# A change to a kernel

A Trainium2 kernel in raw Bass. Each change is traced through the code before it is run; then its result is given, and at the end why.

## The inputs

From the reference program:

~~~python
D_MODEL = 1024
BATCH = 1
SEQ = 256
DEPTH = 1
HEAD_DIM = 64
DIL_GROUPS = ((128, 1), (512, 4), (2048, 16))
A_HEADS_PER_GROUP = 4
A_HEADS = A_HEADS_PER_GROUP * len(DIL_GROUPS)
A_OUT = A_HEADS_PER_GROUP * HEAD_DIM
B_HEADS = 4
B_V_DIM = 2 * HEAD_DIM
B_OUT = B_HEADS * B_V_DIM
C_HEADS = 4
C_OUT = C_HEADS * HEAD_DIM
IDX_HEADS = 8
IDX_DIM = 64
TOPK_MAX = 256
D_FF = 2816
NUM_BUCKETS = 32
MAX_DISTANCE = 2048
BIAS_HEADS = A_HEADS + B_HEADS + C_HEADS
Q_BLOCK = 128
RMS_EPS = 1e-6
A_QKV_COLS = 3 * A_HEADS * HEAD_DIM
B_QK_COLS = 4 * B_HEADS * HEAD_DIM
B_V_COLS = B_HEADS * B_V_DIM
C_COLS = C_HEADS * HEAD_DIM + 2 * HEAD_DIM
IDX_COLS = IDX_HEADS * IDX_DIM + IDX_DIM + IDX_HEADS
GATE_COLS = 3 * D_MODEL
N_IN = A_QKV_COLS + B_QK_COLS + B_V_COLS + C_COLS + IDX_COLS + GATE_COLS
CTX_LEN = 256
GRID_W = 64
HY_WIDTH = 512
HY_BANDS = 16
HY_EMB = 2 * HY_BANDS + 1
HY_FILTER_ORDER = 64
HY_DECAY_TARGET = 1e-2
HY_DECAY_SHORT = 0.3
HY_DECAY_LONG = 1.5
def setup_inputs(seed=0):
    out = dict(first_inputs(seed))
    for name, value in second_inputs(seed + 1).items():
        if name != "x":
            out[name + "_2"] = value
    return out
def setup_inputs(seed=0):
    import zlib
    import numpy as np
    out = dict(_drawn_inputs(seed))
    spreads = {}
    factors = {'diff_lambda': 3.464,
     'hy_conv_b_2': 3.187,
     'hy_ffn_b1_2': 4.201,
     'hy_ffn_b2_2': 2.736,
     'hy_freq_2': 7.518,
     'rw_ln_b_2': 7.163}
    for name, (base, spread) in spreads.items():
        noise = np.random.default_rng([zlib.crc32(name.encode()), seed]).standard_normal(out[name].shape)
        drawn = base * np.exp(spread * noise) if base else spread * noise
        out[name] = jnp.asarray(drawn.astype(out[name].dtype))
    for name, factor in factors.items():
        out[name] = (out[name] * factor).astype(out[name].dtype)
    return out
~~~

## The kernel

This version passes the check below. Parts that the changes do not touch are left out, as marked.

~~~python
import math
from contextlib import ExitStack
import concourse.bass as bass
import numpy as np
from concourse import mybir
P = 128
T = 256
TT = T // P
D = 1024
KC = D // P
D_FF = 2816
FC = D_FF // P
# ... lines 13 to 25 left out
RW_WIDTH = 512
# ... lines 27 to 195 left out
        self.nc, self.g, self.S, self.src, self.xn, self.j = nc, g, S, src, xn, j
# ... lines 197 to 243 left out
        self.nc, self.g, self.S, self.src, self.gain, self.pair, self.first = nc, g, S, src, gain, pair, first
# ... lines 245 to 258 left out
        nc, g, S = self.nc, self.g, self.S
# ... lines 260 to 272 left out
        nc, g, S = self.nc, self.g, self.S
# ... lines 274 to 287 left out
        S = Sems(nc, ctx, "setup")
# ... lines 289 to 295 left out
        block = ctx.enter_context(nc.Block(no_gpsimd_drain=True))
# ... lines 297 to 309 left out
        def _(act):
            put_rows(act, VEC_A, VEC_A_ROWS, ROW_A, 0)
            for j, n in enumerate(("hy_freq_2", "hy_ffn_b1_2", "hy_ffn_b2_2")):
                act.dma_start(rows[HY64_ROW + j:HY64_ROW + j + 1, 0, 0:HD], I[n]).then_inc(S["rows"], 16)
                act.dma_start(rows[HY64_ROW + j:HY64_ROW + j + 1, 0, HD:P], I[n]).then_inc(S["rows"], 16)
            act.dma_start(wide[0:8], I["mod_b_2"][0:1, 3 * D:5 * D].rearrange("l (r n) -> (l r) n", n=T)).then_inc(S["rows"], 16)
            act.dma_start(wide[8:12], I["norm2_pre_2"].rearrange("l (r n) -> (l r) n", n=T)).then_inc(S["rows"], 16)
            act.dma_start(buckets[:, 0:BIAS_HEADS], I["rel_bias"]).then_inc(S["buckets"], 16)
            act.dma_start(buckets[:, BIAS_HEADS:], I["k_onehot"]).then_inc(S["buckets"], 16)
            act.dma_start(dmask[:], I["k_dmask"]).then_inc(S["buckets"], 16)
            act.dma_start(lamv[:, 0:256], I["diff_lambda"].rearrange("l a b -> l (a b)").to_broadcast([P, 256])
                          ).then_inc(S["lam"], 16)
            act.wait_ge(S["lamsum"], 1)
            nc.scalar.activation(lamv[:, 258:260], lamv[:, 256:258], ACT.Exp).then_inc(S["lamexp"], 1)
        @block.sync
        def _(sp):
            sp.dma_start(g.ident[:], I["k_ident"]).then_inc(S["ident"], 16)
            put_rows(sp, VEC_B, VEC_B_ROWS, ROW_B, 1)
            sp.dma_start(g.x[:], I["x"].rearrange("b (t p) d -> p (b t) d", p=P)).then_inc(S["x"], 16)
            load_tiles(g, sp, 2)
            load_tiles(g, sp, R)
            sp.dma_start(g.causal[:], I["k_causal"]).then_inc(g.bias_stored, 16)
            sp.wait_ge(S["x"], 16)
            sp.wait_ge(S["dbias"], 1)
            sp.dma_start(g.bias_dram, dbias[:]).then_inc(g.bias_stored, 16)
        @block.tensor
        def _(pe):
            pe.wait_ge(S["ident"], 16)
            pe.wait_ge(S["rows"], n_rows)
            nc.tensor.transpose(g.ps[:, 0, 0:NA], rows[0:NA, 0, :], g.ident[0:NA, 0:NA])
            for h in range(2):
                nc.tensor.transpose(g.ps[:, 3, 12 * h:12 * h + 12], paired(wide[:])[:, 0, h], g.ident[0:12, 0:12])
            nc.tensor.transpose(g.ps[:, 1, 0:NB], rows[0:NB, 1, :], g.ident[0:NB, 0:NB]).then_inc(S["cols"], 1)
            pe.wait_ge(S["buckets"], 48)
            nc.tensor.matmul(g.ps[0:BIAS_HEADS, 2, 0:DIST], buckets[:, 0:BIAS_HEADS], buckets[:, BIAS_HEADS:],
                             start=True, stop=True).then_inc(S["bias_ps"], 1)
        @block.vector
        def _(dve):
            ch = Chain(dve, S["dve"])
            nc.vector.memset(g.ones[:], 1.0)
            dve.wait_ge(S["cols"], 1)
            nc.vector.tensor_copy(g.va[:, 0:NA], g.ps[:, 0, 0:NA])
            nc.vector.tensor_copy(g.vb[:, 0:NB], g.ps[:, 1, 0:NB])
            nc.vector.tensor_copy(g.pairs[:].rearrange("p h r -> p (h r)"), g.ps[:, 3, 0:24])
            dve.wait_ge(S["bias_ps"], 1)
            dve.wait_ge(S["buckets"], 48)
            nc.vector.tensor_tensor(dbias[:], g.ps[0:BIAS_HEADS, 2, 0:DIST], dmask[:], ALU.add).then_inc(S["dbias"], 1)
            dve.wait_ge(S["lam"], 16)
            pair = lamv[:, 0:256].rearrange("p (a b e) -> p a b e", a=2, b=2)
            ch(nc.vector.tensor_tensor(pair[:, :, 0, :], pair[:, :, 0, :], pair[:, :, 1, :], ALU.mult))
            nc.vector.tensor_reduce(lamv[:, 256:258], pair[:, :, 0, :], AX_X, ALU.add).then_inc(S["lamsum"], 1)
            dve.wait_ge(S["lamexp"], 1)
            ch(nc.vector.tensor_tensor(lamv[:, 260:261], lamv[:, 258:259], lamv[:, 259:260], ALU.subtract))
            ch(nc.vector.tensor_scalar(g.lam[:], lamv[:, 260:261], LAM_INIT, None, ALU.add))
LATE = 8
def ffn_phase(nc, g, name, gain_row, beside=None):
    with ExitStack() as ctx:
        S = Sems(nc, ctx, name)
        side = beside(S, ctx, name) if beside else None
        late = [ctx.enter_context(nc.sbuf_tensor(f"{name}_late_{part}", [P, LATE, T], F32R)) for part in ("hi", "lo")]
# ... lines 370 to 380 left out
        block = ctx.enter_context(nc.Block(no_gpsimd_drain=True))
        def both(x):
            return x.rearrange("p (f t) -> p f t", f=2)
        def hidden(m):
            f = 2 * m
            return [x[:, f:f + 2] for x in early] if f < FC - LATE else [x[:, f - FC + LATE:f - FC + LATE + 2] for x in late]
# ... lines 387 to 389 left out
        def _(sp):
            if side:
                side.start_loads(sp)
                for k in range(2 * pairs):
                    load_tiles(g, sp, first + k + R + 1)
                    side.load(sp, k)
                side.load_context(sp)
            load_tiles(g, sp, down0 + pairs + R)
# ... lines 398 to 444 left out
        def _(act):
            entry.act(act)
            if side:
                side.act_start(act)
            def gate(k):
                if side:
                    side.act(act, k) if k < 2 * pairs else side.act_down(act, k - 2 * pairs)
                if k >= 2 * pairs or k % 2:
                    return
                m = k // 2
                act.wait_ge(S["scaled"], m + 1)
                nc.scalar.activation(silu[:, m % 2], silu[:, m % 2], ACT.Silu).then_inc(S["silu"], 1)
            with_splits(lambda i: split_hi(nc, g, act, i) if i >= first + 2 else None, tiles, gate)
        @block.gpsimd
        def _(pool):
            if side:
                side.pool_start(pool)
            pool.wait_ge(S["rstd_copied"], 1)
            for m in range(pairs):
                if side and m == 5:
                    side.pool(pool)
                pool.wait_ge(S["silu"], m + 1)
                nc.gpsimd.tensor_tensor(both(silu[:, m % 2]), both(silu[:, m % 2]), per_token(rstd), ALU.mult).then_inc(S["weighed"], 1)
            if side:
                side.normed.pool(pool)
# ... lines 470 to 506 left out
        self.nc, self.g, self.S, self.pr, self.parts, self.i0, self.n = nc, g, S, pr, parts, i0, n
# ... lines 508 to 555 left out
        S = Sems(nc, ctx, "mix")
# ... lines 557 to 570 left out
            def _(sp):
                load_tiles(g, sp, in0 + n_in + R)
            @block.tensor
            def _(pe):
                entry.pe(pe)
                for k in range(n_in):
                    if k >= 4:
                        pe.wait_ge(S1["copied"], k - 3)
                    column_product(nc, g, pe, in0 + k, ps[:, k % 4, :], entry if k == 0 else None)
# ... lines 580 to 584 left out
            def _(act):
                entry.act(act)
                act.wait_ge(S1["rstd"], 1)
                def copy(k):
                    wait_used(g, act, in0 + k)
                    dst, src = copy_out(k)
                    for t in range(TT):
                        ins = nc.scalar.activation(dst[:, t], src[:, t], ACT.Copy, scale=g.ss[:, 6 + t:7 + t])
                    ins.then_inc(S1["copied"], 1)
                with_splits(lambda i: split_hi(nc, g, act, i) if i >= in0 + 2 else None, tiles, copy)
            @block.vector
            def _(dve):
                entry.dve(dve)
                for i in tiles[2:]:
                    split_lo(nc, g, dve, i)
# ... lines 600 to 603 left out
        S = Sems(nc, ctx, "att")
# ... lines 605 to 620 left out
            def _(sp):
                skew = bass.AP(tensor=g.bias_dram.tensor, offset=0, ap=[[1, P], [DIST, BIAS_HEADS], [1, T]])
                sp.wait_ge(g.bias_stored, 32)
                sp.dma_start(g.bias[:], skew).then_inc(S1["skewed"], 16)
                sp.dma_start(flip[:], g.I["k_flip"]).then_inc(S1["skewed"], 16)
                load_tiles(g, sp, gate0 + 2 + R)
# ... lines 627 to 666 left out
            def _(pool):
                gates.lo(pool, 0)
                gates.lo(pool, 1)
                pool.wait_ge(S1["inverse"], 1)
                for n in (1, 3, 5):
                    nc.gpsimd.tensor_tensor(*scaled(n), ALU.mult).then_inc(S1["unit1"], 1)
                    if n == 1:
                        gates.lo(pool, 2)
                        gates.lo(pool, 3)
                for w in range(4, 10):
                    gates.lo(pool, w)
# ... lines 678 to 746 left out
        S = Sems(nc, ctx, "idx")
# ... lines 748 to 752 left out
        block = ctx.enter_context(nc.Block(no_gpsimd_drain=True))
        pairs = [(t, m) for t in range(TT) for m in range(IDX_HEADS // 2)]
        @block.sync
        def _(sp):
            load_tiles(g, sp, gates.i0 + 3 + R)
        @block.gpsimd
        def _(pool):
            for w in range(10, 14):
                gates.lo(pool, w)
        @block.tensor
        def _(pe):
            for i, (t, m) in enumerate(pairs):
                nk = causal_keys(t)[0]
                if i >= 2:
                    pe.wait_ge(S["relu"], i - 1)
                for u in range(2):
                    lo = HD * u
                    mm = nc.tensor.matmul(ps[:, 2 * (i % 2) + u, 0:nk], qt[lo:lo + HD, QI + m, P * t:P * t + P],
                                          qt[lo:lo + HD, QI + 4, 0:nk], start=True, stop=True)
                mm.then_inc(S["raw"], 1)
                if i in (1, 2, 5, 7):
                    gates.pe(pe, {1: 8, 2: 9, 5: 10, 7: 11}[i])
        @block.scalar
        def _(act):
            gates.copy_out(act, 1)
            for i, (t, m) in enumerate(pairs):
                nk = causal_keys(t)[0]
                if i in (3, 4, 7):
                    gates.hi(act, {3: 10, 4: 11, 7: 12}[i])
                act.wait_ge(S["raw"], i + 1)
                if i >= 2:
                    act.wait_ge(S["added"], 2 * (i - 1))
                b = 2 * (i % 2)
                nc.scalar.activation(relu[:, i % 2, :, 0:nk], ps[:, b:b + 2, 0:nk], ACT.Relu, scale=HD ** -0.5).then_inc(S["relu"], 1)
            gates.hi(act, 13)
# ... lines 788 to 828 left out
        S = Sems(nc, ctx, "sm")
# ... lines 830 to 840 left out
        block = ctx.enter_context(nc.Block(no_gpsimd_drain=True))
# ... lines 842 to 863 left out
        def _(sp):
            load_tiles(g, sp, gates.i0 + gates.n + R)
        @block.gpsimd
        def _(pool):
            for w in range(14, 4 * gates.n):
                gates.lo(pool, w)
# ... lines 870 to 1061 left out
def turn_rows(nc, g, pe, S, src, dst_name, n, bank0=0):
# ... lines 1063 to 1076 left out
def turned_hi(nc, g, act, S, pair, dst_name, n, bank0=0):
# ... lines 1078 to 1080 left out
def turned_lo(nc, g, dve, S, pair, dst_name, n, bank0=0):
# ... lines 1082 to 1088 left out
        S = Sems(nc, ctx, "mo")
# ... lines 1090 to 1099 left out
        block = ctx.enter_context(nc.Block(no_gpsimd_drain=True))
# ... lines 1101 to 1113 left out
        def _(sp):
            load_tiles(g, sp, out0 + 4 + R)
# ... lines 1116 to 1155 left out
        def _(pool):
            for t in range(TT):
                pool.wait_ge(S["gated"], 3 + t)
                nc.gpsimd.tensor_tensor(y[:, t], y[:, t], tmp[:, t], ALU.add).then_inc(S["y_ac"], 1)
# ... lines 1160 to 1288 left out
def allocate(nc, ctx, g):
# ... lines 1290 to 1300 left out
    g.hi_done, g.tiles_split, g.split_used, g.direct_used, g.mod_copied, g.mod_stored = (
        ctx.enter_context(nc.semaphore(n)) for n in ("hi_done", "tiles_split", "split_used", "direct_used", "mod_copied", "mod_stored"))
    g.mod_row = nc.alloc_sbuf_tensor_at("mod_row", [P, T], F32, offset=SPLIT_BASE + 8 * H * WT - 4 * T)
# ... lines 1304 to 1321 left out
def first_block(nc, g, I, ctx, dump=None):
# ... lines 1323 to 1358 left out
PAIRS = 4
# ... lines 1360 to 1369 left out
def second_stream(st, I):
    st.columns("w_state", I["w_in_2"][0], HY_COLS + STATE_LO, HY_COLS + STATE_HI)
    late = LateModulation.stages
    for m in late[0:2]:
# ... lines 1374 to 1376 left out
    for m in late[2:4]:
# ... lines 1378 to 1386 left out
class Modulation:
# ... lines 1388 to 1392 left out
        self.nc, self.g, self.I, self.S, self.ps = nc, g, I, S, g.ps
        n, self.of, self.step_of = 0, {}, {}
# ... lines 1395 to 1413 left out
        I, S = self.I, self.S
# ... lines 1415 to 1429 left out
    def store_sums(self, sp, i):
        sp.wait_ge(self.S["mod_rows"], i + 1)
        for r in range(2):
            sp.dma_start(self.sums_dram[:, r, 256 * i:256 * i + 256], self.rows[r:97 + r:32, i % 2, :]
                         ).then_inc(self.S[f"mod_stored{i % 2}"], 16)
    def load_sums(self, sp):
        S = self.S
        for i in range(2):
            sp.wait_ge(S[f"mod_stored{i}"], 16 * self.n_tiles)
# ... lines 1439 to 1451 left out
        S, ps, mm_, fz = self.S, self.ps, self.nc.tensor.matmul, self.fz
# ... lines 1453 to 1541 left out
        S, nc, g = self.S, self.nc, self.g
# ... lines 1543 to 1546 left out
    def act(self, act, k):
        S, nc = self.S, self.nc
        for i in self.of.get(k, ()):
            act.wait_ge(S["mod_used"], i + 1)
            if i >= 2:
                act.wait_ge(S[f"mod_stored{i % 2}"], 32 * (i // 2))
# ... lines 1553 to 1568 left out
        S, tt = self.S, self.nc.gpsimd.tensor_tensor
# ... lines 1570 to 1578 left out
        S, g, ps, v, arg, k2 = self.S, self.g, self.ps, self.nc.vector, self.arg, self.k2
# ... lines 1580 to 1609 left out
            v.tensor_tensor(g.hs[:, j], ps[:, 7, :], self.inorm[:], ALU.mult).then_inc(S["spectrum"], 1)
        if k == 15:
            dve.wait_ge(S["sides"], 1)
    def dve_end(self, dve, ch):
        S, g, v = self.S, self.g, self.nc.vector
        dve.wait_ge(S["mod_turned"], 1)
        m3 = g.mod[:, 0:4 * KC].rearrange("p (m r) -> p m r", r=2)
        v.tensor_tensor(m3, self.ps[:, 0, 0:4 * KC].rearrange("p (r m) -> p m r", r=2),
                        col(g, "mod_b_2", 0, 2 * KC).unsqueeze(2).to_broadcast([P, 2 * KC, 2]), ALU.add).then_inc(S["mod_read"], 1)
        dve.wait_ge(S["mod_read"], 1)
        for j, (m, r, norm) in enumerate(((1, 0, "norm1_pre_2"), (1, 1, "norm1_pre_2"))):
            ch.add(v.scalar_tensor_tensor(g.scale[:, j, :], m3[:, KC * m:KC * m + KC, r], 1.0, col(g, norm, 0, KC), ALU.add, ALU.mult))
        for j, (m, r) in enumerate(((0, 0), (0, 1))):
            ch.add(v.tensor_copy(g.shift[:, j, :], m3[:, KC * m:KC * m + KC, r]))
        v.tensor_scalar(g.ika[:], col(g, "rw_k_a_2", 0, PAIRS), -1.0, 1.0, ALU.mult, ALU.add)
        ch(v.scalar_tensor_tensor(g.own[:], col(g, "rw_mu_2", 0, RWC), -1.0, col(g, "rw_mu_2", RWC, RWC), ALU.mult, ALU.subtract))
        ch(v.tensor_scalar(g.own[:], g.own[:], 1.0, None, ALU.add))
class LateModulation:
    stages = (2, 3, 4, 5)
    def __init__(self, nc, g, m, bank):
        self.nc, self.g, self.m, self.n = nc, g, m, self.stages.index(m)
        self.out, self.first = g.ps[:, bank, 0:T], g.stream.first[f"mod_{m}"]
    def pe_step(self, pe, k):
        nc, g = self.nc, self.g
        for a in range(4):
            if k == 0:
                wait_tile(g, pe, self.first + a)
            mm = nc.tensor.matmul(self.out[32 * a:32 * a + 1], g.csil[:, k:k + 1], tile3(g, self.first + a, KC)[:, k, :],
                                  start=k == 0, stop=k == KC - 1)
            if k == KC - 1:
# ... lines 1640 to 1653 stand in the diff
def feature_product(g, nc, pe, S, i0, n_chunks, x, banks=4, after={}):
    for n in range(n_chunks):
        i, s = i0 + n // 2, P * (n % 2)
        if n % 2 == 0:
            w = split_pair(g, pe, i, KC)
        if n >= banks:
            pe.wait_ge(S["fcopied"], n - banks + 1)
        for k in range(KC):
            mm = product3(nc, g.ps[:, n % banks, 0:T], [y[:, k, s:s + P] for y in w], [y[:, k, :] for y in x],
                          k == 0, k == KC - 1)
        if n % 2 or n == n_chunks - 1:
            mm.then_inc(g.split_used, 1)
        else:
            mm.then_inc(S["even_chunk"], 1)
        if n in after:
            after[n](pe)
def wait_feature(g, eng, S, i0, n, last):
    if n % 2 or n == last:
        wait_used(g, eng, i0 + n // 2)
    else:
        eng.wait_ge(S["even_chunk"], n // 2 + 1)
def mix_neighbours(v, ch, dst, src, own, prev, nxt, add=None):
    if add is None:
        ch(v.tensor_scalar(dst, src, own, None, ALU.mult))
    else:
        ch(v.tensor_scalar(dst, src, own, add, ALU.mult, ALU.add))
    ch(v.scalar_tensor_tensor(dst[:, 1:T], src[:, 0:T - 1], prev, dst[:, 1:T], ALU.mult, ALU.add))
    return v.scalar_tensor_tensor(dst[:, 0:T - 1], src[:, 1:T], nxt, dst[:, 0:T - 1], ALU.mult, ALU.add)
def load_lora(g, sp, I, d):
    sp.dma_start(g.lora[0:64, :], I["rw_w_up_2"][0, d]).then_inc(g.lora_in, 16)
# ... lines 1684 to 1686 left out
    def __init__(self, nc, g, I, S, sb, keys, banks, squares=None):
        self.nc, self.g, self.I, self.S, self.keys, self.banks = nc, g, I, S, keys, banks
# ... lines 1689 to 1731 left out
        S = Sems(nc, ctx, "ctx")
# ... lines 1733 to 1740 left out
        block = ctx.enter_context(nc.Block(no_gpsimd_drain=True))
        @block.sync
        def _(sp):
            units.load(sp)
            load_tiles(g, sp, i0 + 5)
            load_lora(g, sp, I, 0)
            load_tiles(g, sp, i0 + 5 + R)
        @block.tensor
        def _(pe):
            feature_product(g, nc, pe, S, i0, 9, g.xt2, after={7: units.pe_sums, 8: units.pe_back})
        @block.gpsimd
        def _(pool):
            normed.pool(pool)
            pool.wait_ge(S["keys_mixed"], PAIRS)
            units.pool(pool)
# ... lines 1756 to 1805 left out
        S = Sems(nc, ctx, "proj2")
# ... lines 1807 to 1818 left out
        block = ctx.enter_context(nc.Block(no_gpsimd_drain=True))
        @block.sync
        def _(sp):
            for dst, src in ((fz[:], I["k_fz"].rearrange("(t p) n -> p t n", p=P)), (gi[:], I["k_gi"].rearrange("(k p) n -> p k n", p=P)),
                             (alt[:], I["k_alt"])):
                sp.dma_start(dst, src).then_inc(S["consts"], 16)
            units.load(sp)
            load_lora(g, sp, I, 0)
            load_tiles(g, sp, i0 + nf // 2 + R)
# ... lines 1828 to 1864 left out
        def _(pool):
            pool.wait_ge(S["mixed"], 8)
            nc.gpsimd.tensor_tensor(zh[:, 4:8], zh[:, 4:8], zh[:, 8:12], ALU.mult).then_inc(S["z"], 1)
            pool.wait_ge(S["mixed"], 16)
            units.pool(pool)
# ... lines 1870 to 1949 left out
def recurrence_phase(nc, g, I, z, store, part, st, ctx_only, name):
    with ExitStack() as ctx:
# ... lines 1952 to 1955 left out
        pc = sb("pc", [P, PAIRS, NCH])
        for d in range(2):
            recurrence_inputs(nc, g, I, z, ar, bk, tok, pc, store, part, st, ctx_only, f"{name}{d}", d)
            recurrence_chunks(nc, g, ar, bk, tok, pc, store, part, ctx_only, f"{name}{d}", d)
def recurrence_inputs(nc, g, I, z, ar, bk, tok, pc, store, part, st, ctx_only, name, d):
    with ExitStack() as ctx:
        S = Sems(nc, ctx, name + "i")
        def sb(nm, shape):
            return ctx.enter_context(nc.sbuf_tensor(f"{name}i_{nm}", shape, F32))
        table = sb("table", [P, 1])
        grown, shrunk = sb("grown", [P, PAIRS, T]), sb("shrunk", [P, PAIRS, T])
        ld, av, cum = sb("ld", [P, PAIRS, T]), sb("av", [P, PAIRS, T]), sb("cum", [P, PAIRS, T])
        rated, keys, ebk = sb("rated", [P, PAIRS, T]), sb("keys", [P, PAIRS, T]), sb("ebk", [P, 2, PAIRS, T])
        ps, kk = g.ps, g.kk
        turn0 = 2 if d else 6
        before = States(nc, g, S, store, part, st, ctx_only, 0) if d else None
        late = LateModulation(nc, g, LATE_STAGE[name], 7 if d else 0)
        k, v_, r = z[:, 4:8, :], z[:, 8:12, :], z[:, 0:4, :]
        v = nc.vector
        lora_loads = g.lora_loads
        block = ctx.enter_context(nc.Block(no_gpsimd_drain=True))
        def chunked(x):
            return x.rearrange("p c (n s) -> p c n s", s=CH)
        def onward(x):
            return x[:, ::-1] if d else x
        first, last = (CH - 1, 0) if d else (0, CH - 1)
        later, sooner = (slice(0, CH - 1), slice(1, CH)) if d else (slice(1, CH), slice(0, CH - 1))
        @block.sync
        def _(sp):
            if d == 0:
# ... lines 1986 to 1992 stand in the diff
            for c in range(PAIRS):
                nc.tensor.matmul(ps[:, 2 + c // 2, T * (c % 2):T * (c % 2) + T], g.lora[0:64, P * c:P * c + P],
                                 z[0:64, 12, :], start=True, stop=True).then_inc(S["lora_w"], 1)
                mm = nc.tensor.matmul(ps[:, 4 + c // 2, T * (c % 2):T * (c % 2) + T], g.lora[64:P, P * c:P * c + P],
                                      z[64:P, 12, :], start=True, stop=True)
            mm.then_inc(S["lora"], 1)
# ... lines 1999 to 2005 stand in the diff
                    for k in range(KC):
                        late.pe_step(pe, k)
                if j:
                    pe.wait_ge(S["ready"], j)
                for t in range(TT):
                    if q >= 2:
                        pe.wait_ge(S["tokcopy"], q - 1)
                    for c in range(PAIRS):
                        src = (v_[:, c], ar[:, c, 0], ebk[:, 0, c], ebk[:, 1, c])[j][:, P * t:P * t + P]
                        mm = nc.tensor.transpose(ps[:, turn0 + q % 2, P * c:P * c + P], src, g.ident[:])
                    mm.then_inc(S["tokturn"], 1)
                    q += 1
        @block.scalar
        def _(act):
            for c in range(PAIRS):
                act.wait_ge(S["lora_w"], 2 * (c // 2) + 2)
                nc.scalar.activation(ld[:, c, :], ps[:, 2 + c // 2, T * (c % 2):T * (c % 2) + T], ACT.Sigmoid,
                                     bias=col(g, "rw_w0_2", 4 * d + c)).then_inc(S["log"], 1)
            act.wait_ge(S["lora"], 1)
            for c in range(PAIRS):
                nc.scalar.activation(av[:, c, :], ps[:, 4 + c // 2, T * (c % 2):T * (c % 2) + T], ACT.Sigmoid,
                                     bias=col(g, "rw_a0_2", 4 * d + c)).then_inc(S["rate"], 1)
            nc.scalar.activation(table[:], g.ones[:, 0:1], ACT.Exp)
            act.wait_ge(S["sums"], 1)
            nc.scalar.activation(grown[:], cum[:], ACT.Exp, scale=DECAY).then_inc(S["exp"], 1)
            nc.scalar.activation(shrunk[:], cum[:], ACT.Exp, scale=-DECAY).then_inc(S["exp"], 1)
# ... lines 2032 to 2043 stand in the diff
            for c in range(PAIRS):
                pool.wait_ge(S["rate"], c + 1)
                p_.tensor_scalar(keys[:, c], av[:, c], col(g, "rw_k_a_2", c), g.ika[:, c:c + 1], ALU.mult, ALU.add
                                 ).then_inc(S["keyed"], 1)
            pool.wait_ge(S["bk"], 1)
            pool.wait_ge(S["exp"], 3)
            p_.tensor_tensor(chunked(ebk[:, 0]), chunked(bk[:, :, 0, :]), pc[:].unsqueeze(3).to_broadcast([P, PAIRS, NCH, CH]),
                             ALU.mult).then_inc(S["ready"], 1)
            if not ctx_only:
                pool.wait_ge(S["keys"], 1)
                if d == 0:
                    ins = p_.tensor_copy(store["kmod"], keys[:])
                else:
                    ins = p_.tensor_tensor(store["kmod"], store["kmod"], keys[:], ALU.add)
                ins.then_inc(S["keys_kept"], 1)
        @block.vector
        def _(dve):
            ch = Chain(dve, S["dve"])
            if d:
                before.dve_start()
            states_done = [0]
            def move_state():
                n = states_done[0]
                if d and n < before.moves:
                    before.dve_step(dve, n)
                    states_done[0] += 1
            move_state()
            for c in range(PAIRS):
                dve.wait_ge(S["log"], c + 1)
                ins = v.tensor_tensor_scan(onward(cum[:, c, :]), g.restart[:], onward(ld[:, c, :]), 0.0, ALU.mult, ALU.add)
# ... lines 2074 to 2090 left out
            v.tensor_tensor(bk[:, :, 0, :], rated[:], shrunk[:], ALU.mult).then_inc(S["bk"], 1)
            move_state()
            dve.wait_ge(S["keys"], 1)
            ch(v.tensor_tensor(bk[:, :, 1, :], keys[:], shrunk[:], ALU.mult))
            move_state()
            dve.wait_ge(S["exp"], 3)
            dve.wait_ge(S["ready"], 2)
            v.tensor_tensor(chunked(ebk[:, 1]), chunked(bk[:, :, 1, :]), pc[:].unsqueeze(3).to_broadcast([P, PAIRS, NCH, CH]),
                            ALU.mult).then_inc(S["ready"], 1)
            if not ctx_only:
                ch(v.tensor_tensor(ar[:, :, 1, :], r, grown[:], ALU.mult))
            if d and not ctx_only:
                before.dve_outputs(dve)
            if not ctx_only:
                dve.wait_ge(S["keys_kept"], 1)
CHUNK_ROUNDS = 13
def recurrence_chunks(nc, g, ar, bk, tok, pc, store, part, ctx_only, name, d):
    with ExitStack() as ctx:
        def sb(nm, shape):
            return ctx.enter_context(nc.sbuf_tensor(f"{name}c_{nm}", shape, F32))
        S = Sems(nc, ctx, name + "c")
        ps, v = g.ps, nc.vector
        tm, rm, vtok = part["tm"], part["rm"], store["v"]
        n_raw = 96 if ctx_only else 160
        wide = HD if ctx_only else HD + CH
        its = [(t, h4) for t in range(TT) for h4 in range(2)]
        NQ = len(its)
        raw = sb("raw", [P, NQ, 4, 5 * CH])
        off = sb("off", [P, NQ, 4, 2 * CH])
        both = sb("both", [P, NQ, 8 * P])
# ... lines 2121 to 2127 stand in the diff
        block = ctx.enter_context(nc.Block(no_gpsimd_drain=True))
        def by_heads(x):
            return x.rearrange("p (h n) -> p h n", h=4)
        def spread(q):
            return both[:, q].rearrange("p (k h n) -> p k h n", k=2, h=4)
        def factor(q):
            return by_heads(both[:, q, 0:2 * P])
        def coupled(q):
            return by_heads(both[:, q, 2 * P:2 * P + 4 * wide])
        def ftil(q):
            return by_heads(both[:, q, 2 * P + 4 * wide:2 * P + 8 * wide])
        def read_out(q):
            return by_heads(pair[:, q].rearrange("p k h j -> p (k h j)"))
        def in_halves(x):
# ... lines 2142 to 2150 stand in the diff
        def f1(q):
            return by_heads(front[:, q, 0:4 * wide])
        def yt3(q):
            return pair[:, q, 0]
        def g2c(q):
            return pair[:, q, 1]
        def order():
            for r in range(CHUNK_ROUNDS):
                for q in range(len(its)):
                    yield q, r
        def group(i):
            return slice(CH * i, CH * i + CH)
        def head_columns(h4, hs):
            h = 4 * h4 + 2 * (hs % 2) + hs // 2
            return slice(HD * h, HD * h + HD)
        def bank(q, r):
            return ps[:, 2 * q + (r + 1) % 2, :]
        def own(q):
            return ps[:, 2 * q:2 * q + 2, :].rearrange("p e (k n) -> p (e k) n", k=2)
        def by_chunk(q):
            return ps[:, 2 * q:2 * q + 2, :].rearrange("p b (c n) -> p (b c) n", c=2)
        def slots(q, r):
            return by_heads(bank(q, r)[:, 0:4 * wide])
        def spread_places(q, r):
            first, k0, n = {1: (0, 0, 8), 2: (P, 0, 8), 3: (P, 1, 4)}[r]
            return (bank(q, r)[:, first:first + CH * n].rearrange("p (m j) -> p m j", j=CH),
                    both[:, q].rearrange("p (m c j) -> p m c j", m=8, c=4)[:, 4 * k0:4 * k0 + n])
        @block.tensor
        def _(pe):
            mm_ = nc.tensor.matmul
# ... lines 2181 to 2406 left out
class States:
    def __init__(self, nc, g, S, store, part, st, ctx_only, d):
        self.nc, self.g, self.S, self.store, self.part, self.st, self.ctx_only, self.d = nc, g, S, store, part, st, ctx_only, d
# ... lines 2410 to 2412 left out
    def pe_step(self, pe, n):
        nc, S, st, ps, part = self.nc, self.S, self.st, self.g.ps, self.part
# ... lines 2415 to 2428 left out
        for par in range(2):
            h = 2 * pr_of + par
            nc.tensor.matmul(ps[:, par, 256 * of_t + HD * pr_of:256 * of_t + HD * pr_of + HD], part["g2"][:, of_t, 4 * (pr_of // 2) + 2 * par + pr_of % 2],
                             self.store["v"][:, of_t, HD * h:HD * h + HD], start=n == 0, stop=False, skip_group_check=True)
# ... lines 2433 to 2440 left out
    def dve_start(self):
        if self.ctx_only:
            self.nc.vector.memset(self.st[:, 0], 0.0).then_inc(self.S["state"], 1)
        else:
            self.nc.vector.tensor_copy(self.st[:, 0], self.store["carry"][:, self.d]).then_inc(self.S["state"], 1)
    def dve_step(self, dve, n):
        dve.wait_ge(self.S["moved"], n + 1)
        dst = self.store["carry"][:, self.d] if n == NCH - 1 else self.st[:, n + 1]
        o0 = 256 * (n % 2)
        self.nc.vector.tensor_tensor(dst, self.g.ps[:, 6, o0:o0 + 256].rearrange("p (c e) -> p c e", e=HD),
                                     self.part["rm"][:, self.chunk(n)], ALU.add).then_inc(self.S["state"], 1)
    def dve_outputs(self, dve, ch=None):
        dve.wait_ge(self.S["y"], 1)
        for t in range(TT):
            for par in range(2):
                dst = self.store["y"][:, t, :].rearrange("p (c two e) -> p two c e", two=2, e=HD)[:, par]
                src = self.g.ps[:, par, 256 * t:256 * t + 256].rearrange("p (c e) -> p c e", e=HD)
                ins = self.nc.vector.tensor_tensor(dst, src, dst, ALU.add) if self.d else self.nc.vector.tensor_copy(dst, src)
                if ch:
                    ch.add(ins)
        if ch:
            ch.sync()
def recurrence_states(nc, g, store, part, st, name, d):
    with ExitStack() as ctx:
        S = Sems(nc, ctx, name + "s")
        states = States(nc, g, S, store, part, st, True, d)
        normed = Normed(nc, g, S, g.x, g.xn, 0)
        i0 = g.stream.first["w_in_2"]
        below_splits(nc)
        block = ctx.enter_context(nc.Block(no_gpsimd_drain=True))
        @block.tensor
        def _(pe):
            for n in range(NCH):
                states.pe_step(pe, n)
                if n < 4:
                    normed.pe(pe, n)
        @block.scalar
# ... lines 2478 to 2483 stand in the diff
        def _(dve):
            states.dve_start()
            for n in range(states.moves):
                states.dve_step(dve, n)
                if 1 <= n < 5:
                    normed.dve_lo(dve, n - 1)
                if n < 4:
                    normed.dve_scale(dve, n)
                else:
                    split_lo_quarter(nc, g, dve, i0, n - 4)
GATES_PACE = 2
ROOT_TILE = 6
POST_TILE = 3
def merge_phase(nc, g, I, z, yh, store, part, state):
    with ExitStack() as ctx:
        S = Sems(nc, ctx, "mg")
        def sb(name, shape):
            return ctx.enter_context(nc.sbuf_tensor("mg_" + name, shape, F32))
        gates = sb("gates", [P, TT, 2 * D])
        hsel = sb("hsel", [P, 2])
        slg = sb("slg", [P, T])
        halves = state.rearrange("p (two n) c e -> p two (n c e)", two=2)
        q, post = halves[:, 0].rearrange("p (c n) -> p c n", c=PAIRS), halves[:, 1]
        lng, lnb, gup = (part["g2"].rearrange("p t h n -> p (t h n)")[:, RW_WIDTH * i:RW_WIDTH * i + RW_WIDTH] for i in range(3))
        st = sb("st", [P, TT, 4, RW_HEADS])
        late = g.mod[:, 4 * KC:8 * KC].rearrange("p (m k) -> p m k", m=4)
        post_cols, post_rows = sb("post_cols", [P, 2, KC]), sb("post_rows", [2 * KC, P])
        cen = part["g1"].rearrange("p c n -> p (c n)").rearrange("p (t f) -> p t f", t=TT)
        sq = z[:, 4:8, :].rearrange("p c n -> p (c n)").rearrange("p (t f) -> p t f", t=TT)
        below_splits(nc)
        mixed, tmp = (part[n].rearrange("p n c e -> p (n c e)").rearrange("p (t f) -> p t f", t=TT) for n in ("tm", "rm"))
        ss = sb("ss", [P, 8])
        states = States(nc, g, S, store, part, state, False, 1)
        y, vt = store["y"], store["v"]
        ps, v = g.ps, nc.vector
        i0, hy0, rw0, out0 = (g.stream.first[n] for n in ("w_gates", "hy_proj", "rw_proj", "w_out_2"))
        block = ctx.enter_context(nc.Block(no_gpsimd_drain=True))
        def heads(x):
            return x.rearrange("p t (h e) -> p t h e", e=HD)
        def branch_rows(part, t):
# ... lines 2524 to 2529 stand in the diff
                    sp.dma_start(late[:, n].rearrange("p (j h) -> p j h", h=2), row.rearrange("(j p h) -> p j h", p=P, h=2)
                                 ).then_inc(S["late"], 16)
                else:
                    sp.dma_start(late[:, n], row.rearrange("(k p) -> p k", p=P), allow_slow_non_contiguous=True).then_inc(S["late"], 16)
            load_tiles(g, sp, i0 + R + (NCH - 1) // GATES_PACE + 1)
            sp.wait_ge(S["y"], 1)
            for dst, src in ((lng[:], I["rw_ln_g_2"].to_broadcast([P, RW_WIDTH])), (lnb[:], I["rw_ln_b_2"].to_broadcast([P, RW_WIDTH])),
                             (gup[:], I["rw_g_up_2"][0]), (hsel[:], I["k_headsel"])):
                sp.dma_start(dst, src).then_inc(S["consts"], 16)
            sp.wait_ge(S["post_rows"], 1)
            sp.dma_start(g.post_dram[0].rearrange("j (k p) -> (j k) p", p=P), post_rows[:]).then_inc(S["post_kept"], 16)
            sp.wait_ge(S["post_kept"], 16)
            sp.dma_start(post[:], g.post_dram[0:1, 0].to_broadcast([P, D])).then_inc(S["post"], 16)
            load_tiles(g, sp, out0 + 4)
            freed = {s: max(i for i in range(out0, out0 + R) if i % R in (s, s + 1)) for s in (0, 2)}
            for s in sorted(freed, key=freed.get):
                sp.wait_ge(g.tiles_split, g.stream.rank[freed[s]] + 1)
                load_expert_pair(nc, g, sp, I, s)
        def turned_mixed(part, q):
            return (g.xt2[part][:, 4 * (q % 2):4 * (q % 2) + 4, P * (q // 2):P * (q // 2) + P],
                    ps[:, q, :].rearrange("p (k n) -> p k n", k=4))
        def summed(t):
            return ps[:, 4 + 2 * t:6 + 2 * t, :].rearrange("p b n -> p (b n)")
        def wait_sum(eng, t, last, n):
            if t:
                wait_used(g, eng, last)
            else:
                eng.wait_ge(S["first_tile"], n)
        @block.tensor
        def _(pe):
# ... lines 2560 to 2566 left out
            for i in range(8):
                for n in range(GATES_PACE * i, min(GATES_PACE * (i + 1), NCH)):
                    states.pe_step(pe, n)
# ... lines 2570 to 2589 left out
            for t in range(TT):
                for c in range(PAIRS):
                    mm = nc.tensor.transpose(ps[:, 1 + t, P * c:P * c + P], y[:, t, P * c:P * c + P], g.ident[:])
            mm.then_inc(S["yturn"], 1)
            pe.wait_ge(S["yt"], 2)
            for t in range(TT):
                pe.wait_ge(S["hy_read"], t + 1)
                mm = tile_product(nc, g, pe, g.xt2, rw0, t, PAIRS, True, False)
                if t:
                    mm.then_inc(g.split_used, 1)
                    pe.wait_ge(S["mixed"], 1)
                    turn(0)
                mm = tile_product(nc, g, pe, g.xt2, rw0 + 1, t, PAIRS + 2, False, True)
                mm.then_inc(g.split_used, 1) if t else mm.then_inc(S["first_tile"], 1)
            pe.wait_ge(S["mt"], 1)
            tile_product(nc, g, pe, g.xt2, out0, 0, 0, True, False)
            pe.wait_ge(S["mixed"], 2)
            turn(1)
            tile_product(nc, g, pe, g.xt2, out0 + 1, 0, 2, False, False)
            pe.wait_ge(S["mt"], 3)
            tile_product(nc, g, pe, g.xt2, out0, 1, 0, True, False).then_inc(g.split_used, 1)
            tile_product(nc, g, pe, g.xt2, out0 + 1, 1, 2, False, False).then_inc(g.split_used, 1)
            pe.wait_ge(S["mt"], 4)
            tile_product(nc, g, pe, g.xt2, out0 + 2, 0, 4, False, False)
            tile_product(nc, g, pe, g.xt2, out0 + 3, 0, 6, False, True).then_inc(S["first_tile"], 1)
            tile_product(nc, g, pe, g.xt2, out0 + 2, 1, 4, False, False).then_inc(g.split_used, 1)
            tile_product(nc, g, pe, g.xt2, out0 + 3, 1, 6, False, True).then_inc(g.split_used, 1)
        @block.scalar
        def _(act):
            def gate(i):
# ... lines 2620 to 2625 stand in the diff
                    nc.scalar.activation(slg[:], z[:, 13, :], ACT.Sigmoid).then_inc(S["slg"], 1)
                if k == ROOT_TILE:
                    act.wait_ge(S["var"], 1)
                    nc.scalar.activation(st[:, :, 2], st[:, :, 1], ACT.Sqrt).then_inc(S["root"], 1)
                if k >= 2:
                    gate(k - 2)
                if k == POST_TILE + 1:
                    act.wait_ge(S["post_turned"], 1)
                    nc.scalar.copy(post_rows[:], ps[0:2 * KC, 3, 0:P]).then_inc(S["post_rows"], 1)
            nc.scalar.copy(g.xt2[0][:, 0:4], yh[:]).then_inc(S["yh_hi"], 1)
            for i in (hy0 + 2, hy0 + 3, hy0 + 4):
                split_hi(nc, g, act, i)
            act.wait_ge(S["yturn"], 1)
            for t in range(TT):
                nc.scalar.copy(*branch_rows(0, t)).then_inc(S["yt_hi"], 1)
            split_hi(nc, g, act, out0 + 1)
            def hi(q):
                act.wait_ge(S["mt_turned"], q + 1)
                nc.scalar.copy(*turned_mixed(0, q)).then_inc(S["mt_hi"], 1)
            for q in range(4):
                hi(q)
            for i in (out0 + 2, out0 + 3):
                split_hi(nc, g, act, i)
            for t in range(TT):
                wait_sum(act, t, out0 + 3, 2)
                nc.scalar.activation(tmp[:, t], summed(t), ACT.Square, accum_out=ss[:, t:t + 1]).then_inc(S["ss"], 1)
                act.wait_ge(S["mean"], t + 1)
                nc.scalar.activation(ss[:, 4 + t:5 + t], ss[:, 2 + t:3 + t], ACT.Sqrt).then_inc(S["root2"], 1)
                act.wait_ge(S["x"], t + 1)
                nc.scalar.activation(tmp[:, t], g.x[:, t], ACT.Square, accum_out=g.ss[:, t:t + 1]).then_inc(S["next_ss"], 1)
# ... lines 2656 to 2658 left out
        def _(dve):
# ... lines 2660 to 2666 left out
            dve.wait_ge(S["late"], 64)
            mod_b3, mod_b4, norm2 = (g.pairs[:].rearrange("p h (m j) -> p m j h", m=3)[:, m] for m in range(3))
            router_shift, router_scale = (x[:, 2, :].rearrange("p (j h) -> p j h", h=2) for x in (g.shift, g.scale))
            shift2, scale2 = (late[:, n].rearrange("p (j h) -> p j h", h=2) for n in (1, 2))
            ch.add(v.tensor_tensor(router_shift, shift2, mod_b3, ALU.add))
            ch.add(v.tensor_tensor(router_scale, scale2, mod_b4, ALU.add))
            for j, (n, m) in enumerate(((0, 2), (3, 5))):
                ch.add(v.tensor_tensor(post_cols[:, j], late[:, n], col(g, "mod_b_2", KC * m, KC), ALU.add))
# ... lines 2675 to 2680 left out
            for c in range(PAIRS):
                ch(v.scalar_tensor_tensor(q[:, c], z[:, c], col(g, "rw_r_k_2", c), store["kmod"][:, c], ALU.mult, ALU.mult))
# ... lines 2683 to 2770 left out
        S = Sems(nc, ctx, "rt")
# ... lines 2772 to 2783 left out
        block = ctx.enter_context(nc.Block(no_gpsimd_drain=True))
        @block.sync
        def _(sp):
            sp.dma_start(rw[:].rearrange("p (j h) e -> p j (h e)", h=2), I["router_w_2"][0].rearrange("(j p h) e -> p j (h e)", p=P, h=2)
                         ).then_inc(S["consts"], 16)
            sp.dma_start(iota[:], I["k_iota"]).then_inc(S["consts"], 16)
            for n in range(R, EX_LATE, 2):
                load_expert_pair(nc, g, sp, I, n)
# ... lines 2792 to 2828 left out
        def _(act):
            act.wait_ge(S["turned"], 1)
            for k in range(4, 8):
                ins = nc.scalar.activation(xt[:, k], ps[:, k // 2, T * (k % 2):T * (k % 2) + T], ACT.Identity,
                                           scale=gain[:, k:k + 1], bias=shift[:, k:k + 1])
                if k > 5:
                    ins.then_inc(S["xt_late"], 1)
            act.wait_ge(S["max"], 1)
            for t in range(TT):
                nc.scalar.activation(aff[:, t], ps[:, 4, NE * t:NE * t + NE], ACT.Exp, bias=st[:, t, 1:2],
                                     accum_out=st[:, t, 2:3]).then_inc(S["exp"], 1)
            for t in range(TT):
                nc.scalar.copy(xn_hi[:, t], g.xn[:, t]).then_inc(S["xn_hi"], 1)
        @block.gpsimd
        def _(pool):
            nc.gpsimd.memset(zero, 0.0).then_inc(S["zeroed"], 1)
            pool.wait_ge(S["logits"], 1)
            for t in range(TT):
                pool.wait_ge(S["xn_hi"], t + 1)
                nc.gpsimd.tensor_tensor(xn_lo[:, t], g.xn[:, t], xn_hi[:, t].bitcast(F32), ALU.subtract).then_inc(S["xn_lo"], 1)
# ... lines 2849 to 2880 left out
def expert_phase(nc, g, I, xet, mt, aff, out_dram):
    with ExitStack() as ctx:
        S = Sems(nc, ctx, "ex")
# ... lines 2884 to 2890 left out
        g.ex_late = sb("late", [P, ER - EX_LATE, WT])
# ... lines 2892 to 2894 left out
        block = ctx.enter_context(nc.Block(no_gpsimd_drain=True))
# ... lines 2896 to 3029 left out
def second_block(nc, g, I, out_dram, dump=None):
    with ExitStack() as ctx:
# ... lines 3032 to 3034 left out
        with ExitStack() as rec:
# ... lines 3036 to 3038 left out
            late, yh = sr("kmod_y", [P, 2, PAIRS * T]), sr("yh", [P, 4, T])
            g.hs = late[:].rearrange("p a n -> p (a n)").rearrange("p (k n) -> p k n", k=4)
# ... lines 3041 to 3054 left out
            store = {"v": sr("vtok", [P, TT, RW_WIDTH]), "carry": sr("carry", [P, 2, PAIRS, HD]),
                     "kmod": late[:, 0].rearrange("p (c n) -> p c n", c=PAIRS), "y": late[:, 1].rearrange("p (t f) -> p t f", t=TT)}
            with ExitStack() as c1:
                g.xn = c1.enter_context(nc.sbuf_tensor("xn_lat", [P, TT, D], F32))
                context_phase(nc, g, I, z)
                with ExitStack() as c2:
                    part, st = recurrence_parts(nc, c2, True, "rc")
                    recurrence_phase(nc, g, I, z, store, part, st, True, "rc")
                    recurrence_states(nc, g, store, part, st, "rc1", 1)
# ... lines 3064 to 3066 left out
            recurrence_phase(nc, g, I, z, store, part, st, False, "rl")
            merge_phase(nc, g, I, z, yh, store, part, st)
# ... lines 3069 to 3131 left out
    g.I = I
# ... lines 3133 to 3146 left out
    arrays, I = {}, {}
# ... lines 3148 to 3150 left out
        I[name] = nc.dram_tensor(f"in_{name}", a.shape, mybir.dt.from_np(a.dtype), kind="ExternalInput").ap()
    for name, a in (constants() | constants_2()).items():
        arrays[name] = a
        I[name] = nc.dram_tensor(name, a.shape, mybir.dt.from_np(a.dtype), kind="ExternalInput").ap()
# ... lines 3155 to 3158 left out
~~~

## The check

Each version is built for the chip and then run in the instruction-level simulator with its race detector on. The run must end, and the outputs must be finite and agree with the reference within bounds. A version can fail by a data race, a semaphore race, a deadlock, NaN or inf, wrong values, a read of memory that it has not written, or a refusal by the build. The simulator fills memory that was never written with NaN and refuses most reads of bytes that still belong to an earlier tile. The race detector takes semaphore waits and drains, with what follows from them, as order. Queue order serves between TensorE's matmuls and transposes, except in the row-tile case below; on another engine it does not order a compute instruction's write after an earlier compute instruction's read, whatever the distance. It also counts as data races, when nothing orders them, two engines on one PSUM bank and 32-partition quadrant, reads included; two matmuls from different row tiles of one tiling mode into one bank and quadrant; and two Pool instructions in which different Q7 cores both read or both write the same 16 partitions, the cores being counted from each operand's start partition. A wait on an engine's compute instruction covers its earlier compute instructions. Most reads of SBUF or PSUM bytes last written under another tensor's name are refused, padding included.

## Change 1, to the kernel above

~~~diff
--- before.py
+++ after.py
@@ -1640,14 +1640,14 @@
                 mm.then_inc(g.direct_used, 1)
     def act_copy(self, act):
         act.wait_ge(self.g.direct_used, 4 * self.n + 4)
+        if self.n:
+            act.wait_ge(self.g.mod_stored, 16 * self.n)
         self.nc.scalar.copy(self.g.mod_row[:], self.out).then_inc(self.g.mod_copied, 1)
     def load_next(self, sp):
         load_tiles(self.g, sp, self.first + 4 + R)
-    def store(self, sp):
-        sp.wait_ge(self.g.mod_copied, self.n + 1)
-        sp.dma_start(late_sums(self.g)[self.n].rearrange("(a n) -> a n", n=T), self.g.mod_row[0:97:32, :]).then_inc(self.g.mod_stored, 16)
-    def wait_stored(self, sp):
-        sp.wait_ge(self.g.mod_stored, 16 * self.n + 16)
+    def store(self, act):
+        act.wait_ge(self.g.mod_copied, self.n + 1)
+        act.dma_start(late_sums(self.g)[self.n].rearrange("(a n) -> a n", n=T), self.g.mod_row[0:97:32, :]).then_inc(self.g.mod_stored, 16)
 def late_sums(g):
     return g.post_dram[32:34].rearrange("a j d -> (a j) d")
 LATE_STAGE = {"rc0": 2, "rc1": 3, "rl0": 4, "rl1": 5}
@@ -1986,7 +1986,6 @@
                 sp.wait_ge(S["lora"], 1)
                 load_lora(g, sp, I, 1)
             late.load_next(sp)
-            late.store(sp)
         @block.tensor
         def _(pe):
             pe.wait_ge(g.lora_in, 32 * lora_loads)
@@ -1999,7 +1998,8 @@
             if d:
                 for n in range(NCH):
                     before.pe_step(pe, n)
-                    late.pe_step(pe, n)
+                    for k in range(2 * n, min(2 * n + 2, KC)):
+                        late.pe_step(pe, k)
             q = 0
             for j in range(d, 4):
                 if j == 1 and d == 0:
@@ -2032,12 +2032,14 @@
             nc.scalar.activation(pc[:], chunked(cum[:])[:, :, :, last], ACT.Exp, scale=DECAY).then_inc(S["exp"], 1)
             q = 0
             for j in range(d, 4):
+                if j == 1:
+                    late.act_copy(act)
                 for t in range(TT):
                     act.wait_ge(S["tokturn"], q + 1)
                     dst = store["v"][:, t, :] if j == 0 else tok[:, j - 1, t, :]
                     nc.scalar.copy(dst, ps[:, turn0 + q % 2, :]).then_inc(S["tokcopy"], 1)
                     q += 1
-            late.act_copy(act)
+            late.store(act)
         @block.gpsimd
         def _(pool):
             p_ = nc.gpsimd
@@ -2121,7 +2123,6 @@
         front = sb("front", [P, NQ, 12 * CH])
         pair = sb("pair", [P, NQ, 2, 4, CH])
         eye = g.pat[:, 0:CH]
-        late = LateModulation(nc, g, LATE_STAGE[name], 0)
         RAW, SPREAD, FLIPPED, TWO, LOW3, FACTOR, FTIL, KM = 1, 2, 4, 6, 7, 8, 9, 10
         G2 = KM if ctx_only else KM + 1
         KEPT, HIGH, YT3, F1, COUPLED, RM = 2, 3, 6, 7, 8, 9
@@ -2142,9 +2143,6 @@
             return x.rearrange("p h (e j) -> p h e j", e=2)
         def twice(x):
             return x.unsqueeze(2).to_broadcast([P, 4, 2, CH])
-        @block.sync
-        def _(sp):
-            late.wait_stored(sp)
         own_half = g.halves[:, 0:2 * CH].rearrange("p (e j) -> p e j", e=2).unsqueeze(1).to_broadcast([P, 4, 2, CH])
         def flipped(q):
             return front[:, q].rearrange("p (k c j) -> p k c j", k=3, c=4)
@@ -2478,6 +2476,7 @@
         def _(act):
             for q in range(4):
                 normed.act_hi(act, q)
+            act.wait_ge(g.mod_stored, 32)
             for i in range(i0, i0 + AHEAD):
                 split_hi(nc, g, act, i)
         @block.vector
@@ -2524,6 +2523,7 @@
             return (g.xt2[part][:, PAIRS:2 * PAIRS, P * t:P * t + P], ps[:, 1 + t, :].rearrange("p (c n) -> p c n", c=PAIRS))
         @block.sync
         def _(sp):
+            sp.wait_ge(g.mod_stored, 64)
             for n, m in enumerate(LateModulation.stages):
                 row = late_sums(g)[n]
                 if m in (3, 4):
@@ -2620,6 +2620,7 @@
                 wait_used(g, act, i0 + i)
                 nc.scalar.activation(gates[:, :, 256 * i:256 * i + 256],
                                      ps[:, 4 + i % 2, :].rearrange("p (t n) -> p t n", t=TT), ACT.Sigmoid).then_inc(S["gates"], 1)
+            act.wait_ge(g.mod_stored, 64)
             for k in range(10):
                 split_hi(nc, g, act, i0 + k)
                 if k == 1:
~~~

### Trace

1. Hunks in diff order.
 - `LateModulation`: `act_copy` gains `act.wait_ge(self.g.mod_stored, 16 * self.n)` for n > 0. `store` takes the Activation queue. `wait_stored` goes.
 - `recurrence_inputs`, sync: `late.store(sp)` goes.
 - Tensor, d = 1: late steps run two per `n` (bank 7, `direct_used`).
 - Scalar: `late.act_copy(act)` moves to j == 1, and `late.store(act)` is placed last.
 - `recurrence_chunks`: `late` and the sync block with `wait_stored` go.
 - `recurrence_states`: Activation waits `mod_stored` 32 before `split_hi`.
 - `merge_phase`: sync and Activation each wait `mod_stored` 64.

2. Late steps for d = 1. `slice(CH * i, CH * i + CH)` with four groups over 128 rows gives CH = 32, so NCH = 8 with T = 256, and KC = 8. New trips: n = 0 gives k = 0, 1; n = 1 gives 2, 3; n = 3 gives 6, 7; n = 4 gives `range(8, 8)`, empty. Each k runs once and in order, with `start` at k = 0 and `stop` at 7. The tile waits stay at k = 0, n = 0. The four outputs begin at partitions 0, 32, 64 and 96, hence in four quadrants. Zero regions on trn2 are per bank × quadrant, as the Trainium skill's PSUM page states, so the four starts do not clear each other. The sums are the same.

3. Does the earlier copy collide in PSUM? With d = 0 the late bank is 0. The printed users of other banks are the lora products (2 to 5) and the transposes (`turn0 = 6`: 6 and 7). With d = 1 the late bank is 7: `before` uses `ps[:, par, ...]` (0 and 1) and 6, and the transposes use 2 and 3. While Activation reads bank 7, PE may be in `before.pe_step` for n = 4 to 7, in other banks. The copy waits `direct_used` at 4·n + 4, which comes from the k = 7 matmuls of this stage, and no later matmul of the phase writes that bank. No collision is visible. The copy still reads all 128 partitions as it did, with the same earlier contents in the rows that no matmul writes.

4. Deadlock, d = 0. PE does j = 0 (q = 0, 1, no `tokcopy` wait), then at j == 1 the eight late steps, then q = 2 with `tokcopy` 1. Activation does the two j = 0 copies (`tokcopy` 2), then `act_copy` on `direct_used`. PE's late steps wait only for tiles, and for nothing that Activation does after the copy. The order closes.

5. Deadlock, d = 1. Activation blocks at its first j (j = 1) before any `tokcopy`. It has by then issued `log`, `rate` and the three `exp` increments. PE needs n = 3 to finish k = 7, so DVE must have made the earlier state moves. DVE's moves are interleaved with waits on `log`, `keys` and `exp`, which rest on Activation work ahead of the copy and on Pool. Some DVE lines are left out, but PE runs all eight `before.pe_step` ahead of its first transpose in both versions. The moves can therefore never have needed `tokturn` or `tokcopy`. No cycle.

6. Late store on Activation. `act.wait_ge(self.g.mod_copied, self.n + 1)` precedes the DMA, and the copy that raises it is earlier on the same queue; completion is awaited by semaphore, not by queue order. Activation can issue plain hardware DMAs. The source rows `0:97:32` and the destination are unchanged. `late` in the scalar function is the object made in `recurrence_inputs`. Legal.

7. `mod_row` rewritten while a DMA reads it? Stage 0: copy, DMA, total 16. Stage 1's copy first waits 16; stage 2's waits 32; stage 3's waits 48. Each wait needs the full count of all stores so far, so the DMA has landed before the overwrite.

8. Semaphore race? Since store n + 1 follows copy n + 1, which follows the wait for 16·(n + 1), only one store is ever in flight. The wait at 32 in the states phase can be met only by stores 0 and 1, and the wait at 64 only by all four. The DMA page's warning about two DMAs sharing one semaphore does not apply.

9. Bytes of `mod_row`: offset `SPLIT_BASE + 8 * H * WT - 4 * T`, the last 1 KiB of the split area. Could chunk scratch reach it, now that `wait_stored` is gone? Chunk scratch per partition is raw 10240, off 4096, both 16384, front 6144, pair 4096: 40960 bytes. The removed wait sat on sync only and never held DVE, PE or Activation in that block. Its removal thus exposes no new access inside the chunk block; a scratch write over those bytes would already have been unordered with the store in the checked version.

10. Input scratch and the earlier copy: seven arrays of 4096 bytes, `ebk` of 8192 and a small `table`, about 36 KiB. This lies on the same base and within the chunk scratch's 40 KiB, so by step 9 it does not reach `mod_row` either. If it did overlap, moving the copy ahead of the last `ebk` transposes would destroy data; the sizes close that.

11. Phases after a store. After rc0 comes rc0c, then rc1i, whose copy waits 16. After rc1 comes rc1c, then `recurrence_states`: `normed.act_hi` runs first, then the wait for 32, then `split_hi`. DVE's `split_lo_quarter` forms the low part from the high part of tile `i0`. Its wait is left out, but it must follow `split_hi`, and so follows the 32. Projection splits come in later blocks, behind that.

12. After rl0: rl1i waits 48. After rl1: rl1c, then merge. Activation waits 64 before its first `split_hi`, so DVE's low parts follow it as well. Sync waits 64 before `row = late_sums(g)[n]` is loaded, so all four DRAM rows have landed. This replaces the old ordering through the chunk block.

13. Split area under another name: the copy writes the whole `[P, T]` of `mod_row` before each store reads it, so the store never reads split bytes. Splits from the previous phase are behind the block boundary.

14. Loads: `late.load_next(sp)` keeps its place and waits for slots freed by PE. Sync without a store only finishes sooner. A block without a sync function already exists in `recurrence_states`.

15. Weighing. No fault was found in values, PSUM, semaphore counts or order. The riskiest new access is the store left in flight across the chunk block while its source lies in the split area. It is closed by `act.wait_ge(g.mod_stored, 32)`, by the 64 waits in merge and by the wait in `act_copy`. The residual doubt is in the left-out low-split waits. The forecast is a pass.

Verdict before the run: it passes the check (chance of passing: 88 in 100).

### Result

The version passed the check. It also gave the right result on a Trainium2 chip.

## Why change 1 passed

A near version failed with a data race:

~~~text
RaceCondition: Single-core race (core 0)
WRITE(split_lo_51) without proper synchronization with prior op READ(mod_row_49) that updates mod_stored to 64, but this WRITE only waited on mod_stored >= 48. The prior op is SDMA packets on HWDGE queue of Activation (qActDynamicHW) engines 0,1,2,3 (#33 on engine 0).
Prior Instruction I-13684 : ACT DMACopy wait:S[mod_copied]>=4 out=[dt.float32@gated_post_norms_set+68608:[[256, 4], [1, 256]]] in=[dt.float32@mod_row_49_set:[[8192, 4], [1, 256]]] queue=qActDynamicHW mode=Copy oob_is_err=True cce_op=AluOpType.bypass single_packet=False ant_dge_precooked=False  update:S[mod_stored]+=16
[cut]
~~~

From that version to this one:

~~~diff
--- before.py
+++ after.py
@@ -2621,4 +2621,5 @@
                 nc.scalar.activation(gates[:, :, 256 * i:256 * i + 256],
                                      ps[:, 4 + i % 2, :].rearrange("p (t n) -> p t n", t=TT), ACT.Sigmoid).then_inc(S["gates"], 1)
+            act.wait_ge(g.mod_stored, 64)
             for k in range(10):
                 split_hi(nc, g, act, i0 + k)
~~~

The place that could most easily break is the end of the late store. Its source, `g.mod_row`, sits at `offset=SPLIT_BASE + 8 * H * WT - 4 * T`, inside the split area, and `late.store(act)` leaves the DMA in flight when the input block ends. The removed `late.wait_stored(sp)` no longer waits for it. The next phase that splits tiles must therefore wait for the store itself.

In the merge that is Activation's `act.wait_ge(g.mod_stored, 64)`, just before the loop with `split_hi(nc, g, act, i0 + k)`. The near version differs by this line alone. Its message names a WRITE to `split_lo_51` against the READ of `mod_row_49` by I-13684, the fourth store (`S[mod_copied]>=4`, `updates mod_stored to 64`), and the write had waited only for 48. That 48 is the wait in `act_copy` with self.n = 3. Sync's own wait for 64 did not order the split write.

With the line, the passing run shows the low split ordered too, likely because it follows the high split; those lines are left out. After the second store, `act.wait_ge(g.mod_stored, 32)` in `recurrence_states` plays the same part. Between stages, `act_copy` waits 16, 32 and 48 before overwriting `mod_row`. The rule, from the message and the check, is that a compute instruction's write after a DMA's read needs semaphore waits or drains, with what follows from them, that cover the DMA's read: here, a wait on the DMA's semaphore; the Trainium skill's DMA page takes the full increment as completion.

The trace in hindsight. The forecast was right. Step 12 decided it: Activation's wait for 64 before the first `split_hi`, and the near message confirms that place. Step 10's "so by step 9 it does not reach `mod_row` either" has no address bound behind it: step 9 counted 40960 bytes and argued that the removed sync wait held no other engine, so that a scratch write over those bytes would already have been unordered with the store in the checked version, which passed. Its "the sizes close that" rests on this too: the sizes alone set no address. The 36 KiB count itself is right. Steps 11 and 12 rested on left-out lines for the low split following the high one; the pass, beside the near failure, settles that for the merge. The pass also settles the order in the states phase and the doubt over scratch reaching `mod_row`, as far as the race detector sees. Dropping the wait for 32 was not run.

To carry over. When a DMA store from a buffer that shares bytes with a later work area is no longer awaited at once, check that the next phase that writes the area waits for that store's full count on a queue which its writers follow; a wait on sync alone did not cover the split write here.
